# A change to a kernel

A Trainium2 kernel in Tile. Each change is traced through the code before it is run; then its result is given, and at the end why.

## The inputs

From the reference program:

~~~python
D_MODEL = 2048
BATCH = 1
SEQ = 256
DEPTH = 1
DEC_BATCH = 8
DEC_SEQ = 4
PAST_LEN = 2048
PAGE_SIZE = 128
EXPAND = 2
D_MIX = EXPAND * D_MODEL
D_RET = D_MIX // 2
D_RWKV = D_MIX - D_RET
RET_HEADS = 8
RET_HEAD_DIM = D_RET // RET_HEADS
RWKV_HEAD_DIM = 64
RWKV_HEADS = D_RWKV // RWKV_HEAD_DIM
DECAY_LORA = max(32, int(round(1.8 * math.sqrt(D_RWKV) / 32)) * 32)
A_LORA = DECAY_LORA
RET_CHUNK = 128
ROPE_THETA = 10000.0
NORM_EPS = 1e-6
GN_EPS = 1e-5
RWKV_GN_EPS = 64e-5
RET_Q = 0
RET_K = RET_Q + D_RET
RET_V = RET_K + D_RET
RET_G = RET_V + D_RET
RW_R = RET_G + D_RET
RW_K = RW_R + D_RWKV
RW_V = RW_K + D_RWKV
RW_G = RW_V + D_RWKV
RW_WD = RW_G + D_RWKV
RW_AD = RW_WD + DECAY_LORA
N_IN = RW_AD + A_LORA
N_SHIFT = 3 * D_RWKV + DECAY_LORA + A_LORA
kernel_name = 'hymba_retention_rwkv7_adaln_step'
_first_inputs = setup_inputs
_narrow_inputs = setup_inputs
~~~

The reference program's inputs, by name, type and shape:

~~~text
x_prompt: float32 [1, 256, 2048]
x_sample: float32 [8, 4, 2048]
c_prompt: float32 [1, 2048]
c_sample: float32 [8, 2048]
state_ret: float32 [1, 8, 8, 256, 256]
state_rwkv: float32 [1, 8, 32, 64, 64]
state_shift: float32 [1, 8, 2048]
norm_w: float32 [1, 2048]
w_ada: float32 [1, 2048, 6144]
b_ada: float32 [1, 6144]
w_in: float32 [1, 2048, 16576]
mu_shift: float32 [1, 6336]
w0_decay: float32 [1, 2048]
w2_decay: float32 [1, 96, 2048]
a0: float32 [1, 2048]
a2: float32 [1, 96, 2048]
k_k: float32 [1, 2048]
k_a: float32 [1, 2048]
r_k: float32 [1, 32, 64]
ln_x_w: float32 [1, 2048]
ln_x_b: float32 [1, 2048]
w_out: float32 [1, 4096, 2048]
final_norm_w: float32 [2048]
~~~

## The kernel

This version passes the check below. Parts that the changes do not touch are left out, as marked.

~~~python
import math
from contextlib import ExitStack
import numpy as np
import concourse.bass as bass
import concourse.tile as tile
from concourse import mybir
from concourse._compat import with_exitstack
F32 = mybir.dt.float32
F32R = mybir.dt.float32r
AF = mybir.ActivationFunctionType
ALU = mybir.AluOpType
AX = mybir.AxisListType
PSUM = bass.MemoryType.PSUM
P = 128
D = 2048
KT = D // P
TP = 256
NB = 8
TS = 4
NS = NB * TS
NR = TP + NS
C_PREV = 0
C_PR = NB
C_SM = NB + TP
NH = NB + NR
RH = 8
WH = 32
LORA = 96
C_SHIFT = (8192, 10240, 12288)
C_RWG = 14336
C_LORA = 16384
CH = 32
HB = CH // 2
NC = TP // CH
LAMBDA = math.exp(-0.5)
def _consts():
# ... lines 37 to 39 left out
    def add(name, a):
        a = np.asarray(a, np.float32)
        full = np.zeros((P, int(np.prod(a.shape[1:]))), np.float32)
        full[: a.shape[0]] = a.reshape(a.shape[0], -1)
        parts.append((name, full))
    inv = (10000.0 ** (-np.arange(P) / P)).astype(np.float32)
    pos = np.concatenate([np.arange(TP), np.tile(2048 + np.arange(TS), NB)]).astype(np.float32)
# ... lines 47 to 52 left out
    same = (s // TS) == (t // TS)
# ... lines 54 to 67 left out
    live = (p % 32) < 8
# ... lines 69 to 85 left out
CONSTS, CW = _consts()
CFIRST = CW["cos"][0]
GAM = [1.0 - 2.0 ** (-5.0 - h) for h in range(RH)]
@with_exitstack
def tile_hybrid_step(
    ctx: ExitStack,
    tc: tile.TileContext,
    x_prompt, x_sample, c_prompt, c_sample, state_ret, state_rwkv, state_shift,
    norm_w, w_ada, b_ada, w_in, mu_shift, w0_decay, w2_decay, a0, a2, k_k, k_a,
    r_k, ln_x_w, ln_x_b, w_out, final_norm_w, consts,
    y_prompt, y_sample, ret_p, rwkv_p, shift_p, ret_s, rwkv_s, shift_s,
):
    nc = tc.nc
    load = nc.sync.dma_start
    store = nc.sync.dma_start
    MUL, ADD, SUB = ALU.mult, ALU.add, ALU.subtract
    ctx.enter_context(tc.manual_schedule())
    cp = ctx.enter_context(tc.tile_pool(name="cp", bufs=1))
    wp = ctx.enter_context(tc.tile_pool(name="wp", bufs=1))
    pacc = ctx.enter_context(tc.tile_pool(name="pacc", bufs=3, space=PSUM))
    ptp = ctx.enter_context(tc.tile_pool(name="ptp", bufs=3, space=PSUM))
    pch = ctx.enter_context(tc.tile_pool(name="pch", bufs=2, space=PSUM))
    yp = ctx.enter_context(tc.tile_pool(name="yp", bufs=1))
    mx = ctx.enter_context(tc.tile_pool(name="mx", bufs=1))
    rw_ctx = ctx.enter_context(ExitStack())
    rwp = rw_ctx.enter_context(tc.tile_pool(name="rw", bufs=1))
    hp_ctx = ctx.enter_context(ExitStack())
    hp_ = hp_ctx.enter_context(tc.tile_pool(name="hp", bufs=1, side="right"))
    def tps(name):
        return ptp.tile([P, 512], F32, tag="tp", name=name)
    def mm(out, lhsT, rhs, start=True, stop=True):
        T.matmul(out, lhsT, rhs, start=start, stop=stop)
    def tt(eng, out, in0, in1, op):
        eng.tensor_tensor(out=out, in0=in0, in1=in1, op=op)
    def stt(out, in0, scalar, in1, op0, op1):
        V.scalar_tensor_tensor(out=out, in0=in0, scalar=scalar, in1=in1, op0=op0, op1=op1)
    def ts(eng, out, in0, s1, s2, op0, op1=None):
        if op1 is None:
            eng.tensor_scalar(out=out, in0=in0, scalar1=s1, scalar2=None, op0=op0)
        else:
            eng.tensor_scalar(out=out, in0=in0, scalar1=s1, scalar2=s2, op0=op0, op1=op1)
    def act(out, in_, func, scale=1.0, bias=0.0):
        S.activation(out=out, in_=in_, func=func, bias=bias, scale=scale)
    c9 = lambda t: t.rearrange("p (c t) -> p c t", t=CH)
    bb = lambda t: t.rearrange("p (b t) -> p b t", t=TS)
    r128 = lambda ap: ap.rearrange("a (n f) -> (a n) f", f=P)
    quad = lambda h, i: slice(64 * h + 32 * i, 64 * h + 32 * i + 32)
    hs2 = [slice(0, 64), slice(64, 128)]
    ha2 = [slice(0, 32), slice(64, 96)]
    cst0 = cp.tile([P, CFIRST], F32, name="cst0")
    cst1 = cp.tile([P, CONSTS.shape[1] - CFIRST], F32, name="cst1")
    def K(name):
        o, n = CW[name]
        return cst0[:, o:o + n] if o < CFIRST else cst1[:, o - CFIRST:o - CFIRST + n]
    idn = K("ident")
    y = yp.tile([P, 32, NR], F32, name="y")
    yf = y.rearrange("p a b -> p (a b)")
    pt1 = cp.tile([P, P], F32, name="pt1")
    pt2 = cp.tile([P, 96], F32, name="pt2")
    der = cp.tile([P, 48 + 64], F32, name="der")
    modG = cp.tile([P, KT, 9], F32, name="modG")
    modS = rwp.tile([P, 32, 9], F32, tag="on", name="modS")
    cT = cp.tile([P, 9 * KT + 32], F32, name="cT")
    nhalf = cp.tile([P, 18], F32, name="nhalf")
    mul = cp.tile([LORA, 4], F32, name="mul")
    twd = cp.tile([LORA, NR], F32, name="twd")
    tad = cp.tile([LORA, NR], F32, name="tad")
    HS = rwp.tile([P, KT, 9], F32, tag="itmp", name="HS")
    Hhi = hp_.tile([P, KT, NH], F32R, name="Hhi")
    Hlo = hp_.tile([P, KT, NH], F32R, name="Hlo")
    class Ctx:
        def __init__(self):
            self.done, self.urgent, self.dep = {}, False, 0.0
        def ready(self):
            return max(self.done.values(), default=0.0)
    clk = {"PE": 0.0, "DVE": 0.0, "ACT": 0.0, "POOL": 0.0, "DMA": 0.0}
    cur = [Ctx()]
    LAT = 0.2
    SAME = 0.12
    def account(eng, cost):
        c = cur[0]
        t = max([clk[eng], clk["PE"]] + [v if e != eng else v - LAT + c.dep for e, v in c.done.items() if eng != "PE"])
        clk[eng] = t + cost
        if eng == "PE":
            recent.append((t, cost * weight[0]))
        c.done[eng] = t + cost + LAT
    def free(ap):
        n = 1
        for d in ap.shape[1:]:
            n *= d
        return n
    small, weight = [False], [1.0]
    def c_pe(name, a, k):
        n, m, kk = free(a[0]), a[0].shape[0], a[1].shape[0]
        switch = 0.08 if small[0] and n >= 256 else 0.0
        small[0] = n < 128
# ... lines 182 to 190 left out
    def c_dve(name, a, k):
        if name == "scalar_tensor_tensor" and not isinstance(k["scalar"], float):
            return (free(k["out"]) / 0.96 + 128) * 1e-3
        return (free(k["in_"] if name == "tensor_reduce" else a[1] if name == "bn_stats" else (k["out"] if "out" in k else a[0])) / 0.96 + 62) * 1e-3
    def c_act(name, a, k):
        return (free(k["out"] if "out" in k else a[0]) * 0.94 + 100) * 1e-3
    def c_pool(name, a, k):
        n = free(k["out"] if "out" in k else a[0])
        if k.get("op") == ALU.pow:
            pow_end[0] = max(clk["POOL"], cur[0].ready()) + n * 0.182
        return (n * (182 if k.get("op", k.get("op0")) == ALU.pow else 2.2) + 70) * 1e-3
    class Eng:
        def __init__(self, name, e, cost):
            self.name, self.e, self.cost = name, e, cost
        def __getattr__(self, n):
            f = getattr(self.e, n)
            def g(*a, **k):
                account(self.name, self.cost(n, a, k))
                return f(*a, **k)
            return g
    V, S = Eng("DVE", nc.vector, c_dve), Eng("ACT", nc.scalar, c_act)
    G, T = Eng("POOL", nc.gpsimd, c_pool), Eng("PE", nc.tensor, c_pe)
    active, flags = [], {}
    pow_end = [0.0]
    IY = 1
    SP = 99
    SPC = 1.2
    BM = 0.8
    PM = 1.5
    def pool_free():
        return max(clk["POOL"], pow_end[0] + PM)
    LIM = {"DVE": 2, "ACT": 2}
    EARLY = 0.4
    SOON = 1.5
    def spawn(gen, delay=0):
        active.append([gen, Ctx(), clk["PE"] + 0.7 * delay])
    THR = 0
    WIN = 3.4
    recent = []
    def load_of_pe():
        since = clk["PE"] - WIN
        while recent and recent[0][0] < since:
            recent.pop(0)
        return sum(c for _, c in recent) / WIN
    def tick(all_=False):
        for item in sorted(active, key=lambda i: not i[1].urgent):
            now = clk["PE"]
            if not all_ and load_of_pe() < THR:
                break
            if max(item[1].ready(), item[2]) > now + EARLY:
                continue
            if not item[1].urgent and any(clk[e] > now + LIM[e] for e in LIM):
                continue
            old, cur[0] = cur[0], item[1]
# ... lines 245 to 248 left out
            cur[0] = old
    def flag(name):
        flags[name] = cur[0].ready()
    def wait(*names):
        while not all(n in flags for n in names):
            yield
        cur[0].done["flag"] = max(flags[n] for n in names)
        yield
    def pace(us=0.7):
        cur[0].done["DMA"] = clk["PE"] + us
        yield
    def dma(us):
        clk["DMA"] = max(clk["DMA"], clk["PE"]) + us
        return clk["DMA"] + 2.2
    def drain(*names):
        n0 = 0
        while not all(n in flags for n in names):
            tick(True)
            clk["PE"] += 0.2
            n0 += 1
            assert n0 < 20000, (names, [(i[0].__name__, i[0].gi_frame.f_lineno) for i in active], sorted(map(str, flags)))
    RAW, SPL, AHEAD, GR = 6, 4, 3, 3
    blocks = []
    PB = 0.3
    VC = 1.0
    HOL = 0
    SLK = 1
    ADA_TAGS = ("b4", "vkt", "s0b", "s0b", "AR", "BKt", "SC", "BK", "UV", "XR")
    class Block:
        def __init__(self, src, slots, after=None, before=None, is_split=True, width=512):
            self.src, self.slots, self.after = src, slots, ({} if after is None else after)
            self.before, self.is_split, self.width = before, is_split, width
            self.raw = self.hi = self.lo = None
            self.step, self.free, self.ticks, self.tag, self.at = 0, 1e9, 1, None, (0, 2)
        def load(self):
            if self.tag is None:
                self.raw = wp.tile([P, 512], F32, tag="raw", name="raw", bufs=RAW)
            else:
                self.raw = mx.tile([P, 1024], F32, tag=self.tag, name="raw", bufs=ADA_TAGS.count(self.tag))
            k = self.src.shape[0] // P
            load(out=self.raw[:, :self.width].rearrange("p (k c) -> p k c", k=k),
                 in_=self.src.rearrange("(k p) c -> p k c", p=P))
            self.there = dma(self.width * 1.43e-3)
        def prep(self, step, slack=False):
            self.step = step + 1
            if not self.is_split:
                return
            a = slice(0, self.width)
            old, cur[0] = cur[0], Ctx()
            if step == 0:
                self.hi = wp.tile([P, 512], F32R, tag="hi", name="whi", bufs=SPL)
                S.copy(self.hi[:, a], self.raw[:, a])
            else:
                self.lo = wp.tile([P, 512], F32R, tag="lo", name="wlo", bufs=SPL)
                pool = clk["DVE"] > clk["PE"] + VC and pool_free() < clk["PE"] + PB
                tt(G if pool else V, self.lo[:, a], self.raw[:, a], self.hi[:, a].bitcast(F32), SUB)
                self.free = cur[0].ready()
            cur[0] = old
    def wblocks(src, ncol, kgroups, widths, rhs, n, evacs, before=None, spare=None, kc=2, merge=True):
        accs = [None] * len(widths)
        out = []
        last = len(kgroups) - 1
        for ki, k0 in enumerate(kgroups):
            slots, after = [], {}
            blk = Block(src[k0 * P:(k0 + kc) * P], slots, after, before if ki == 0 else None, width=kc * ncol)
            mine = [[(blk, k0 + k2, j, k2, kind) for k2 in range(kc) for kind in (0, 1)] +
                    [(blk, k0 + k2, j, k2, 2) for k2 in range(kc)] for j in range(len(widths))]
            if len(widths) == 1:
                seq, blk.at = mine[0], (0, 2)
            elif ki == 0 and merge:
                held, seq, blk.at = mine[1], mine[0], (0, 1)
            elif ki == 1 and merge:
                seq, blk.at = mine[0] + held + mine[1], (4, 5)
            else:
                seq, blk.at = mine[0] + mine[1], (0, 2)
            def slot(part, ki=ki):
                for b, k, j, k2, kind in part:
                    w, o = widths[j], sum(widths[:j])
                    first = k == kgroups[0] and kind == 0
                    if first:
                        pool, tag = {"ch": (pch, "ch"), "tp": (ptp, "tp")}.get(spare[j] if spare else "", (pacc, "acc"))
                        accs[j] = pool.tile([P, 512], F32, tag=tag, name="acc2" if spare else "acc")
                    a = slice(k2 * ncol + o, k2 * ncol + o + w)
                    rh, rl = rhs(k)
                    mm(accs[j][:w, :n], (b.lo if kind == 2 else b.hi)[:, a], rl if kind == 1 else rh,
                       start=first, stop=(ki == last and k2 == kc - 1 and kind == 2))
            for i in range(0, len(seq), GR):
                slots.append(lambda part=seq[i:i + GR], slot=slot: slot(part))
            if ki == last:
                for j in range(len(widths)):
                    after[(3 * kc // GR) * (j + 1) - 1] = (lambda j=j: evacs(j, accs[j]))
            out.append(blk)
        return out
    loaded = [0]
    ring = {}
    def feed(n):
        while loaded[0] < n:
            b = blocks[loaded[0]]
            q, lim = ring.setdefault(b.tag, []), RAW if b.tag is None else ADA_TAGS.count(b.tag)
            if len(q) >= lim and q[-lim].free > clk["PE"] + HOL:
                break
            q.append(b)
            b.load()
            loaded[0] += 1
    def go(final=False):
        i = go.pos
        n = len(blocks)
        while i < n:
            if not final and i + 16 > n:
                break
            feed(n)
            b = blocks[i]
            while b.step < 2:
                b.prep(b.step)
            clk["PE"] = max(clk["PE"], b.there)
            if b.before:
                b.before()
            m = len(b.slots)
            for s in range(m):
                b.slots[s]()
                if s in b.after:
                    old, cur[0] = cur[0], Ctx()
                    cur[0].done["PE"] = clk["PE"] + LAT
                    b.after[s]()
                    cur[0] = old
                t, left = i + 1, AHEAD
                while t < n and (not blocks[t].is_split or blocks[t].step == 2):
                    left -= blocks[t].is_split
                    t += 1
                if (t < n and blocks[t].raw is not None and (left > 1 or left == 1 and s in b.at) and
                        blocks[t].there < clk["PE"] + SOON):
                    blocks[t].prep(blocks[t].step, left <= SLK)
                if s == m - 1:
                    b.free = min(b.free, clk["PE"] + LAT)
                feed(n)
                for _ in range(b.ticks):
                    tick()
# ... lines 386 to 389 left out
    def ada_blocks(n):
        out, box = [], {}
        per = 4 if n < 16 else 2
        nb = KT // per
        for kb in range(nb):
            blk = Block(w_ada[0, kb * per * P:(kb + 1) * per * P, n * 256:(n + 1) * 256], [], {}, None, False,
                        per * 256)
            if n < 16:
                blk.tag = ADA_TAGS[ada_tag[0] % len(ADA_TAGS)]
                ada_tag[0] += 1
            def slot(kb=kb, blk=blk):
                k0 = per * kb
                if k0 == 0 or per == 2 and kb % 2 == 0:
                    box["ps"] = tps("adaps")
                ps = box["ps"]
                for k in range(k0, k0 + per):
                    mm(ps[32 * (k % 4):32 * (k % 4) + 32, 0:256], cT[:, 9 * k:9 * k + 32],
                       blk.raw[:, (k - k0) * 256:(k - k0 + 1) * 256],
                       start=(k < 4 or per == 2), stop=(k >= KT - 4 or per == 2))
                old, cur[0] = cur[0], Ctx()
                cur[0].done["PE"] = clk["PE"] + LAT
                if kb == (1 if per == 2 else nb - 1):
                    if ada_done:
                        drain(ada_done[-1])
                    ada_done.append(("ada", n))
                    box["sb"] = mx.tile([P, 256], F32, tag="adasb", name="adasb")
                    S.copy(box["sb"], ps[:, 0:256])
                elif per == 2 and kb % 2 == 1:
                    tt(V, box["sb"], ps[:, 0:256], box["sb"], ADD)
                if kb == nb - 1:
                    spawn(fin(cur[0].ready()))
                cur[0] = old
            blk.slots.append(slot)
            blk.ticks = (kb % 2) if per == 2 else 4 if kb == nb - 1 else 0
            out.append(blk)
        def fin(t):
            cur[0].done["sb"] = t
            yield
            ps2 = tps("adat")
            for f in range(2):
                mm(ps2[:, 16 * f:16 * f + 9], box["sb"][:, f * P:(f + 1) * P], K("selada"))
            src = ps2[:, 0:32].rearrange("p (f i) -> p f i", f=2)[:, :, 0:9]
            bia = pt1[:, 2 * n:2 * n + 2].unsqueeze(2).to_broadcast([P, 2, 9])
            dst = modS[:, 2 * n:2 * n + 2, :] if n < 16 else modG[:, 2 * n - 32:2 * n - 30, :]
            if n // 8 == 1:
                stt(dst, src, 1.0, bia, ADD, ADD)
                nw = pt1[:, 48 + 2 * (n - 8):50 + 2 * (n - 8)].unsqueeze(2).to_broadcast([P, 2, 9])
                tt(V, dst, dst, nw, MUL)
            else:
                tt(V, dst, src, bia, ADD)
            flag(("ada", n))
        return out
    c9h = [mx.tile([9, 1024], F32, tag=t, name="c9") for t in ("AR", "BKt")]
    ada0 = ada_blocks(0)
    blocks.extend(ada0)
    feed(1)
    for i in range(2):
        load(out=c9h[i][0:1, :], in_=c_prompt[:, i * 1024:(i + 1) * 1024])
        load(out=c9h[i][1:9, :], in_=c_sample[:, i * 1024:(i + 1) * 1024])
    load(out=cst0, in_=consts[:, 0:CFIRST])
    pr1 = mx.tile([P, P], F32, tag="kf", name="pr1")
    pr2 = mx.tile([96, P], F32, tag="khi", name="pr2")
    xt = [yf[:, 0:D], yf[:, D:2 * D]]
    xs, ssr = yf[0:NS, 2 * D:3 * D], yf[0:NB, 3 * D:4 * D]
    feed(2)
    load(out=pr1[0:48, :], in_=r128(b_ada))
    load(out=pr1[48:64, :], in_=r128(norm_w))
    feed(3)
    load(out=pr1[64:112, :], in_=r128(mu_shift[:, 0:3 * D]))
    load(out=pr1[112:128, :], in_=r128(w0_decay))
    feed(4)
    rows = [(pr2[16 * i:16 * i + 16, :], r128(a))
            for i, a in enumerate((a0, k_k, k_a, r_k.rearrange("a h d -> a (h d)"), ln_x_w, ln_x_b))]
    for i in range(2):
        load(out=xt[i], in_=x_prompt[0, i * P:(i + 1) * P, :])
        for o, a in rows[3 * i:3 * i + 3]:
            load(out=o, in_=a)
    load(out=xs, in_=x_sample.rearrange("b t d -> (b t) d"))
    load(out=ssr, in_=state_shift[0])
    load(out=mul[:, 0:2], in_=mu_shift[:, 3 * D:].rearrange("a (j p) -> p (a j)", p=LORA))
    G.memset(nhalf, -0.5)
    V.memset(cT[:, 9 * KT:], 0.0)
    for i in range(2):
        th = mx.tile([9, 1024], F32, tag="SC", name="th")
        act(th, c9h[i], AF.Tanh, scale=0.5)
        stt(c9h[i], th, 1.0, c9h[i], ADD, MUL)
    ps = tps("cps")
    for k in range(KT):
        T.transpose(ps[:, 16 * k:16 * k + 9], c9h[k // 8][:, k % 8 * P:(k % 8 + 1) * P], idn[0:9, 0:9])
    act(cT[:, 0:9 * KT].rearrange("p (k i) -> p k i", i=9), ps[:, 0:256].rearrange("p (k i) -> p k i", k=KT)[:, :, 0:9], AF.Copy, scale=0.5)
    ps = tps("pps")
    T.transpose(ps[:, 0:P], pr1, idn)
    V.tensor_copy(pt1, ps[:, 0:P])
    ts(V, der[:, 0:48], pt1[:, 64:112], -1.0, 1.0, MUL, ADD)
    ts(V, der[:, 48:64], pt1[:, 112:128], 0.5, None, MUL)
    st = cp.tile([P, 4], F32, name="st")
    st2 = cp.tile([P, 4], F32, name="st2")
    G.memset(st, 1.0)
    G.memset(st2, 1.0)
    for i, a in enumerate((xt[0], xt[1], xs)):
        n = a.shape[0]
        for hh, acc in enumerate((st, st2)):
            junk = mx.tile([P, 1024], F32, tag="BK" if hh else "UV", name="junk")
            S.activation(out=junk[:n], in_=a[:, hh * 1024:(hh + 1) * 1024], func=AF.Square, accum_out=acc[:n, i:i + 1])
    tt(G, st, st, st2, ADD)
    ts(G, st, st, 1.0 / D, 1e-6, MUL, ADD)
    tt(G, st, st, nhalf[:, 0:4], ALU.pow)
    for i, a in enumerate((xt[0], xt[1], xs)):
        ts(V, a, a, st[:a.shape[0], i:i + 1], None, MUL)
    ps = tps("pps2")
    T.transpose(ps[:, 0:96], pr2, idn[0:96, 0:96])
    V.tensor_copy(pt2, ps[:, 0:96])
    ts(V, der[:, 64:80], pt2[:, 0:16], 0.5, None, MUL)
    ts(V, der[:, 80:96], pt2[:, 32:48], 0.5, None, MUL)
    ts(V, der[:, 96:112], pt2[:, 32:48], -0.5, 1.0, MUL, ADD)
    ts(V, mul[:, 2:4], mul[:, 0:2], -1.0, 1.0, MUL, ADD)
    def hnorm(k):
        f = slice(k * P, (k + 1) * P)
        ps = tps("hps")
        T.transpose(ps[:, C_PR:C_PR + P], xt[0][:, f], idn)
        T.transpose(ps[:, C_PR + P:C_PR + 2 * P], xt[1][:, f], idn)
        T.transpose(ps[:, C_SM:C_SM + NS], xs[:, f], idn[0:NS, 0:NS])
        T.transpose(ps[:, 0:NB], ssr[:, f], idn[0:NB, 0:NB])
        hf = rwp.tile([P, NH], F32, tag="wc", name="hf", bufs=2)
        S.copy(hf[:, 0:NB], ps[:, 0:NB])
        ts(V, hf[:, C_PR:C_SM], ps[:, C_PR:C_SM], modS[:, 16 + k, 0:1], modS[:, k, 0:1], MUL, ADD)
        sv = bb(hf[:, C_SM:])
        tt(V, sv, bb(ps[:, C_SM:C_SM + NS]), modS[:, 16 + k, 1:9].unsqueeze(2).to_broadcast([P, NB, TS]), MUL)
        tt(V, sv, sv, modS[:, k, 1:9].unsqueeze(2).to_broadcast([P, NB, TS]), ADD)
        S.copy(Hhi[:, k, :], hf)
        tt(V, Hlo[:, k, :], hf, Hhi[:, k, :].bitcast(F32), SUB)
        G.tensor_copy(HS[:, k, 0:1], hf[:, C_SM - 1:C_SM])
        G.tensor_copy(HS[:, k, 1:9], sv[:, :, TS - 1])
    def h_gen(k):
        yield from wait(("ada", k // 2), ("ada", 8 + k // 2))
        hnorm(k)
        yield
        flag(("h", k))
    def mixed(acc, dst, w, mu, omu):
        act(dst[:w], acc[:w, C_PR:NH], AF.Identity, scale=omu)
        stt(dst[:w, 1:TP], acc[:w, C_PR:C_SM - 1], mu, dst[:w, 1:TP], MUL, ADD)
        dv, sv = bb(dst[:w, TP:NR]), bb(acc[:w, C_SM:NH])
        stt(dv[:, :, 1:TS], sv[:, :, 0:TS - 1], mu, dv[:, :, 1:TS], MUL, ADD)
        stt(dv[:, :, 0], acc[:w, 0:NB], mu, dv[:, :, 0], MUL, ADD)
    def w_tile(name, tag="wc"):
        return rwp.tile([P, NH], F32, tag=tag, name=name, bufs=2)[:, 0:NR]
    def silu2(dst, ps):
        t = w_tile("sgt")
        act(t, ps, AF.Tanh, scale=0.5)
        act(dst, ps, AF.Copy, scale=0.5)
        stt(dst, t, 1.0, dst, ADD, MUL)
    shift_rhs = lambda k: (Hhi[:, k, :], Hlo[:, k, :])
    plain_rhs = lambda k: (Hhi[:, k, C_PR:NH], Hlo[:, k, C_PR:NH])
    KG = tuple(range(0, KT, 2))
    def in_group(c0, shift, evacs, before=None, ncol=256, widths=(P, P), spare=None, merge=True):
        return wblocks(w_in[0, :, c0:c0 + ncol], ncol, KG, widths, shift_rhs if shift else plain_rhs,
                       NH if shift else NR, evacs, before, spare, merge=merge)
    def lora_evac(j, acc):
        dst = (twd, tad)[j]
        mixed(acc, dst, LORA, mul[:, j:j + 1], mul[:, 2 + j:3 + j])
        if j == 0:
            act(twd, twd, AF.Tanh)
        else:
            flag("lora")
    eps_ = []
    for i in range(2):
        ep = rwp.tile([P, NC, 33], F32, name=f"ep{i}")
        es = rwp.tile([P, NB, 5], F32, name=f"es{i}")
        V.memset(ep[:, :, 0:1], 1.0)
        V.memset(es[:, :, 0:1], 1.0)
        eps_.append((ep, es))
    keep = rwp.tile([P, NR], F32, name="keep")
    V.memset(keep, 1.0)
    V.memset(keep[:, 0:TP:CH], 0.0)
    V.memset(keep[:, TP:NR:TS], 0.0)
    def shift_gen():
        for g in range(4):
            ps = tps("shp")
            for i in range(4):
                T.transpose(ps[0:9, i * P:(i + 1) * P], HS[:, 4 * g + i, :], idn)
            so = mx.tile([9, 512], F32, tag="b4", name="sho")
            S.copy(so, ps[0:9, :])
            yield
            store(out=shift_p[0, :, g * 512:(g + 1) * 512], in_=so[0:1, :])
            store(out=shift_s[0, :, g * 512:(g + 1) * 512], in_=so[1:9, :])
            yield
    def rwkv_blocks(q):
        f0 = 256 * q
        PT = [2 * q, 2 * q + 1]
        B = {"q": q}
        col = lambda a, b: (lambda p: a[:, b + PT[p]:b + PT[p] + 1])
        w0h, a0h, kah, kaq = col(der, 48), col(der, 64), col(der, 80), col(der, 96)
        kkc, rkc, lnw, lnb = col(pt2, 16), col(pt2, 48), col(pt2, 64), col(pt2, 80)
        yd = lambda p: y[:, 16 + PT[p], :]
        sg = y[:, 2 * q:2 * q + 2, :]
        r = y[:, 16 + 2 * q:18 + 2 * q, :]
        def before():
            if q > 0:
                drain(("bk", q - 1))
            B["w2"] = w2 = rwp.tile([LORA, 2, 256], F32, tag="w2", name="w2")
            load(out=w2[:, 0, :], in_=w2_decay[0, :, f0:f0 + 256])
            load(out=w2[:, 1, :], in_=a2[0, :, f0:f0 + 256])
            B["w2t"] = clk["PE"] + 6.0
            B["em"] = rwp.tile([P, 2, NR], F32, tag="em", name="em")
            B["ta"] = rwp.tile([P, 2, NR], F32, tag="ta", name="ta")
            B["dec"] = [rwp.tile([P, 16], F32, tag=f"dec{p}", name="dec", bufs=2) for p in range(2)]
            spawn(lora_gen(), 4)
            spawn(main_gen())
        def load_state():
            spawn(state_gen())
        def state_gen():
            if q > 0:
                yield from wait(("out", q - 1, 0), ("out", q - 1, 1))
            B["s0r"] = []
            for p in range(2):
                s0r = rwp.tile([P, NB, 2, 32], F32, tag=f"s0r{p}", name="s0r")
                for h in range(2):
                    for kh in range(2):
                        for vh in range(2):
                            load(out=s0r[64 * h + 32 * kh:64 * h + 32 * kh + 32, :, vh, :],
                                 in_=state_rwkv[0, :, 2 * PT[p] + h, 32 * vh:32 * vh + 32,
                                                32 * kh:32 * kh + 32].rearrange("b v k -> v b k"))
                            t = dma(0.19)
                            yield from pace()
                B["s0r"].append(s0r)
            cur[0].done["DMA"] = t
            yield
            flag(("s0r", q))
        def evac(what):
            def f(j, acc):
                if what == "g":
                    silu2(sg[:, j, :], acc[:, :NR])
                else:
                    i = "rkv".index(what)
                    if what != "r" and j == 0:
                        if q > 0:
                            drain(("bps", q - 1))
                        B[what + "w"] = rwp.tile([P, 2, NR], F32, tag=what + "w", name=what + "w")
                    dst = r[:, j, :] if what == "r" else B[what + "w"][:, j, :]
                    ti = 16 * i + PT[j]
                    mixed(acc, dst, P, pt1[:, 64 + ti:65 + ti], der[:, ti:ti + 1])
                if j == 1:
                    flag((what, q))
            return f
        def lora_gen():
            w2, em, ta = B["w2"], B["em"], B["ta"]
            cur[0].done["DMA"] = B["w2t"]
            yield
            yield from wait("lora")
            if q > 0:
                yield from wait(("bps", q - 1))
            t1s = []
            for p in range(2):
                zps = tps("zps")
                mm(zps[:, 0:NR], w2[:, 0, p * P:(p + 1) * P], twd)
                t1 = w_tile("t1", "wb")
                act(t1, zps[:, 0:NR], AF.Tanh, scale=0.5, bias=w0h(p))
                t1s.append(t1)
                yield
                aps = tps("aps")
                mm(aps[:, 0:NR], w2[:, 1, p * P:(p + 1) * P], tad)
                act(ta[:, p], aps[:, 0:NR], AF.Tanh, scale=0.5, bias=a0h(p))
                yield
            for p in range(2):
                ep, es = eps_[p]
                t1, la = t1s[p], w_tile("la")
                ts(V, t1, t1, 1.0, None, ADD)
                V.tensor_tensor_scan(out=la, data0=keep, data1=t1, initial=0.0, op0=MUL, op1=ADD)
                yield
                act(ep[:, :, 1:33], c9(la[:, 0:TP]), AF.Exp, scale=-0.5 * LAMBDA)
                act(es[:, :, 1:5], bb(la[:, TP:NR]), AF.Exp, scale=-0.5 * LAMBDA)
                act(em[:, p], la, AF.Exp, scale=0.5 * LAMBDA)
                yield
                V.tensor_copy(B["dec"][p][:, 0:8], ep[:, :, 32])
                V.tensor_copy(B["dec"][p][:, 8:16], es[:, :, 4])
            flag(("la", q))
        def main_gen():
            em, ta = B["em"], B["ta"]
            yield from wait(("k", q))
            kw = B["kw"]
            yield
# ... lines 671 to 673 left out
            for p in range(2):
                sq = w_tile("sq", "wa")
                act(sq, kw[:, p], AF.Square, scale=kkc(p))
                sqs.append(sq)
            yield
            yield from head_sum(sqs, lambda p: sqs[p], True)
            kkn = sqs
            for p in range(2):
                stt(kkn[p], kw[:, p], kkc(p), kkn[p], MUL, MUL)
            yield
            yield from wait(("la", q))
            if q > 0:
                yield from wait(("ops", q - 1))
            AR = mx.tile([P, 2, 9, 2, CH], F32, tag="AR", name="AR")
            for p in range(2):
                ep, es = eps_[p]
                stt(AR[:, p, 0:8, 0, :], c9(kkn[p][:, 0:TP]), -1.0, ep[:, :, 0:32], MUL, MUL)
                stt(bb(AR[:, p, 8, 0, :]), bb(kkn[p][:, TP:NR]), -1.0, es[:, :, 0:4], MUL, MUL)
                yield
            kps = []
            for p in range(2):
                kp = w_tile("kp", "wb")
                act(kp, ta[:, p], AF.Identity, scale=kah(p), bias=kaq(p))
                stt(ta[:, p], ta[:, p], 1.0, kkn[p], ADD, MUL)
                kps.append(kp)
                yield
                tt(V, kp, kp, kw[:, p], MUL)
            yield from wait(("r", q))
            for p in range(2):
                ep, es = eps_[p]
                tt(V, AR[:, p, 0:8, 1, :], c9(r[:, p, 0:TP]), ep[:, :, 1:33], MUL)
                tt(V, bb(AR[:, p, 8, 1, :]), bb(r[:, p, TP:NR]), es[:, :, 1:5], MUL)
                yield
            BK = mx.tile([P, 2, 9, 2, CH], F32, tag="BK", name="BK")
            for p in range(2):
                stt(BK[:, p, :, 0, :], c9(ta[:, p]), 0.5, c9(em[:, p]), MUL, MUL)
                tt(V, BK[:, p, :, 1, :], c9(kps[p]), c9(em[:, p]), MUL)
                yield
                stt(kps[p], r[:, p], rkc(p), kps[p], MUL, MUL)
            flag(("bk", q))
            BKt = mx.tile([P, 2, 9, 64], F32, tag="BKt", name="BKt")
            SC = mx.tile([P, 2, 9, 64], F32, tag="SC", name="SC")
            UV = mx.tile([P, 2, 9, 64], F32, tag="UV", name="UV")
# ... lines 717 to 729 left out
            B["zt"] = mx.tile([P, 1056], F32, tag="b4", name="zt")
            spawn(inv_gen(), 1)
            spawn(turn_gen(BK, BKt))
            yield from wait(("v", q))
            spawn(bonus_gen(kps))
            vw = B["vw"]
# ... lines 736 to 741 left out
            if q > 0:
                yield from wait(("xr", q - 1))
            XR = mx.tile([P, 2, 9, 64], F32, tag="XR", name="XR")
            B["XR"] = XR
            for p in range(2):
# ... lines 747 to 754 left out
                yield from pace(SPC)
            yield from wait(("inv", q), ("bkt", q))
            spawn(sample_gen(), 2)
            yield from chain_gen()
            yield from wait(("smp", q), ("bps", q))
            yield from out_gen()
        def head_sum(src, dst, norm=False):
            hsum = rwp.tile([P, 2, 9], F32, tag="hsum", name="hsum")
            hsh = rwp.tile([P, 2, 9], F32, tag="hsh", name="hsh")
            for p in range(2):
                tq = rwp.tile([P, NR], F32, tag="tq", name="tq")
# ... lines 766 to 777 left out
        def bonus_gen(kps):
            vw = B["vw"]
            yield from head_sum(kps, lambda p: yd(p))
            for p in range(2):
                tt(V, yd(p), yd(p), vw[:, p], MUL)
                yield
            flag(("bps", q))
        def turn_gen(BK, BKt):
            for a in range(2):
                V.transpose(BKt[:, :, :, 32 * a:32 * a + 32], BK[:, :, :, a, :])
                yield
            for h in range(2):
                low, high = BKt[quad(h, 0), :, :, 32:64], BKt[quad(h, 1), :, :, 0:32]
                sw = B["zt"][96:128, 0:576].rearrange("t (p c k) -> t p c k", p=2, c=9)
                S.copy(sw, low)
                S.copy(low, high)
                S.copy(high, sw)
                yield
            flag(("bkt", q))
        def inv_gen():
            SC = B["SC"]
# ... lines 799 to 807 left out
            itmp = rwp.tile([P, 256], F32, tag="itmp", name="itmp")
# ... lines 809 to 829 left out
            B["WT"] = WT = rwp.tile([P, 2, NC, CH], F32, tag="WT", name="WT")
            MR = rwp.tile([P, 2 * NC, HB], F32, tag="MR", name="MR")
# ... lines 832 to 854 left out
        def chain_gen():
# ... lines 856 to 858 left out
            chs = [pch.tile([P, 512], F32, tag="ch", name="ch") for p in range(2)]
            for c in range(NC):
# ... lines 861 to 872 left out
                for p in range(2):
                    for h in hs2:
                        mm(chs[p][h, 128:192], BKt[h, p, c, :], UV[h, p, c, :])
                    sn = rwp.tile([P, 64], F32, tag=f"S{p}", name=f"S{p}", bufs=2)
# ... lines 877 to 882 left out
                    if c < NC - 1:
                        sp = rwp.tile([P, 64], F32, tag=f"SP{p}", name=f"SP{p}")
# ... lines 885 to 888 left out
            for p in range(2):
                so = rwp.tile([P, 64], F32, tag=f"SP{p}", name="so")
# ... lines 891 to 894 left out
        def so_gen(sos):
            for p in range(2):
                for h in range(2):
                    for kh in range(2):
                        store(out=rwkv_p[0, 0, 2 * PT[p] + h, :, 32 * kh:32 * kh + 32].rearrange(
                                  "(vh vl) k -> vl vh k", vl=32),
                              in_=sos[p][64 * h + 32 * kh:64 * h + 32 * kh + 32, :].rearrange(
                                  "p (vh k) -> p vh k", k=32))
                        yield from pace()
        def state_out(p, s0r):
            for h in range(2):
                for kh in range(2):
                    for vh in range(2):
                        store(out=rwkv_s[0, :, 2 * PT[p] + h, 32 * vh:32 * vh + 32,
                                         32 * kh:32 * kh + 32].rearrange("b v k -> v b k"),
                              in_=s0r[64 * h + 32 * kh:64 * h + 32 * kh + 32, :, vh, :])
                        dma(0.19)
                        yield from pace()
            flag(("out", q, p))
        def sample_gen():
            AR, BKt, SC, UV, XR, dec = B["AR"], B["BKt"], B["SC"], B["UV"], B["XR"], B["dec"]
            yield from wait(("s0r", q))
            bm = K("bmask").unsqueeze(2).to_broadcast([P, NB, 64])
            fl = lambda t: t.rearrange("p b v -> p (b v)")
            for p in range(2):
                s0r = B["s0r"][p]
                s0u = mx.tile([P, 2, NB, 64], F32, tag="b4", name="s0u")
# ... lines 922 to 928 left out
                xs_ = rwp.tile([P, 64], F32, tag="bst", name="xs")
# ... lines 930 to 955 left out
        def out_gen():
            SC, UV, XR = B["SC"], B["UV"], B["XR"]
            bst = rwp.tile([P, 18, 6], F32, tag="bst", name="bst")
            gst = rwp.tile([P, 3, 18], F32, tag="gst", name="gst")
# ... lines 960 to 987 left out
            for p in range(2):
                o = XR[:, p]
                tt(V, o, o, gst[:, 2, 9 * p:9 * p + 9].unsqueeze(2).to_broadcast([P, 9, 64]), MUL)
                on = rwp.tile([P, NR], F32, tag="on", name="on")
# ... lines 992 to 1008 left out
    def rtile(shape, tag, bufs=1, dt=F32):
        return mx.tile(shape, dt, tag=tag, name=tag, bufs=bufs)
# ... lines 1011 to 1014 left out
    def ret_blocks(h):
        f0 = 256 * h
        B = {}
        halves = {}
        cs, sn = K("cos"), K("sin")
        def rot(i):
            def f(j, acc):
                if j == 0:
                    after_prev("ret")
# ... lines 1024 to 1033 left out
            return f
        def vev(j, acc):
            if j == 0:
                after_prev("reto")
                B["v"] = rtile([P, 2, NR], "vT")
            S.copy(B["v"][:, j], acc[:, :NR])
            if j == 1:
                flag(("rv", h))
        def gev(j, acc):
            if j == 0:
                after_prev("ret")
                B["g"] = rtile([P, 2, NR], "sgr")
            silu2(B["g"][:, j], acc[:, :NR])
            if j == 1:
                flag(("rg", h))
        def before():
            spawn(mix())
        def after_prev(what):
            if h > 0:
                drain((what, h - 1))
        def mix():
            dj, kdc, eps = K("dj"), K("kd"), K("eps")
            djs, kds, hl = K("djs"), K("kds"), K("hl")
            if h > 0:
                yield from wait(("ret", h - 1))
            S0, there = {}, {}
            def load_s0(i):
                r, x = divmod(i, 2)
                S0[i] = rtile([P, 2, 2, 256], "s0b", 2)
                for gi in range(2):
                    load(out=S0[i][:, gi], in_=state_ret[0, 4 * x + 2 * gi + r, h].rearrange("(dt d) e -> d dt e", d=P))
                there[i] = dma(1.46)
            def next_s0(g, t):
                cur[0].done["DMA"] = t
                yield
                load_s0(g)
            load_s0(0)
            load_s0(1)
            yield from wait(("rv", h))
            q, k, vT = B[0], B[1], B["v"]
            cur[0].urgent = False
# ... lines 1075 to 1078 left out
            def rep(t, dt):
                return t[:, dt, TP:NR].rearrange("p (b t) -> p b t", t=4).unsqueeze(2).to_broadcast([P, NB, 4, 4])
            kvr = rtile([P, 2, 2, P], "kv4")
# ... lines 1082 to 1118 left out
            vf = rtile([P, 256], "vf")
# ... lines 1120 to 1124 left out
            def norm1(*ii):
                for i in ii:
                    V.bn_stats(stats[:, i], on[i])
                    V.bn_aggr(mv[:, i], stats[:, i])
                yield
                a, n = slice(ii[0], ii[-1] + 1), len(ii)
                tt(G, rs[:, a, 0], mv[:, a, 1], eps[:, 3 * h + ii[0]:3 * h + ii[0] + n], ADD)
                tt(G, rs[:, a, 0], rs[:, a, 0], nhalf[:, 0:n], ALU.pow)
                for i in ii:
                    ts(G, rs[:, i, 1:2], mv[:, i, 0:1], rs[:, i, 0:1], -1.0, MUL, MUL)
            def norm2(i):
                act(on[i], on[i], AF.Identity, scale=rs[:, i, 0:1], bias=rs[:, i, 1:2])
# ... lines 1137 to 1158 left out
            vhi = rtile([P, 256], "vhi", dt=F32R)
            kv4 = rtile([P, 3, 256], "kv4", dt=F32R)
# ... lines 1161 to 1210 left out
            yield
            yield from wait(("rg", h), ("rw", h))
            sg = B["g"]
            for et in range(2):
# ... lines 1215 to 1241 left out
    NT = 24
    gate = [b for n in range(16, NT) for b in ada_blocks(n)]
    def with_gate(unit, every=10):
        for i, b in enumerate(unit):
            blocks.append(b)
            if gate and i % every == 0:
                blocks.extend((gate.pop(0), gate.pop(0)))
# ... lines 1249 to 1251 left out
    O = {}
    def split_pair(i, pool=False):
        k0 = korder[i]
        hi, lo = O[i]
        S.copy(hi, y[:, k0:k0 + 2])
        yield
        tt(G if pool else V, lo, y[:, k0:k0 + 2], hi.bitcast(F32), SUB)
        yield
        flag(("ys", k0))
    def first_split():
        yield from wait(("bkt", 7))
        pair = mx.tile([P, 2, 2, NR], F32R, tag="BK", name="ypair")
        O[0] = (pair[:, 0], pair[:, 1])
        yield from split_pair(0)
    late_g = []
    CUT = 24
# ... lines 1268 to 1276 left out
    def out_pool(first, n):
        p2 = ctx.enter_context(tc.tile_pool(name=f"p2{first}", bufs=1, side="right" if first == 1 else "left",
                                            reuse_waits="tile"))
        for i in range(first, first + n):
            O[i] = tuple(p2.tile([P, 2, NR], F32R, name=f"y{part}{i}") for part in ("hi", "lo"))
    def out_before():
        hp_ctx.close()
        out_pool(1, 8)
        spawn(split_gen())
        tick()
    def split_gen():
        cur[0].urgent = True
        for i in range(1, 16):
            if i == 9:
                yield from wait(("rw", 7))
                rw_ctx.close()
                out_pool(9, 7)
            if korder[i] == 14:
                yield from wait(("ret", 7))
            yield from split_pair(i, i % SP == SP - 1)
        load(out=xv[0], in_=x_prompt[0, 0:P, :])
        load(out=xv[1], in_=x_prompt[0, P:TP, :])
        load(out=xv[2], in_=x_sample.rearrange("b t d -> (b t) d"))
        load(out=fw, in_=final_norm_w.rearrange("(a d) -> a d", a=1).to_broadcast([P, D]))
# ... lines 1301 to 1303 left out
    sst = mx.tile([P, 3, KT], F32, tag="adasb", name="sst")
    G.memset(sst, 0.0)
    def out_evac(o0):
        def f(j, acc):
            o = o0 + j
            drain(("ada", 16 + o // 2))
            yt = mx.tile([P, NR], F32, tag=f"rot{o % 2}", name="yt")
            act(yt[:, 0:TP], acc[:, 0:TP], AF.Copy, scale=modG[:, o, 0:1])
            tt(V, bb(yt[:, TP:NR]), bb(acc[:, TP:NR]),
               modG[:, o, 1:9].unsqueeze(2).to_broadcast([P, NB, TS]), MUL)
            spawn(out_gen2(o, yt), 3)
        return f
    def out_gen2(o, yt):
        f = slice(o * P, (o + 1) * P)
        yield from wait("xv")
        ps = tps("otp")
        T.transpose(ps[:, 0:P], yt[:, 0:P], idn)
        T.transpose(ps[:, P:2 * P], yt[:, P:2 * P], idn)
        T.transpose(ps[0:NS, 2 * P:3 * P], yt[:, TP:NR], idn)
        jk = mx.tile([P, 3, P], F32, tag="vT" if o % 2 else "sgr", name="jk")
# ... lines 1324 to 1334 left out
    def out_group(o0, n, kg, kc, before=None):
        return wblocks(w_out[0, :, o0 * P:(o0 + n) * P], n * P, kg, (P,) * n, y_rhs, NR, out_evac(o0), before, kc=kc)
# ... lines 1337 to 1339 left out
        b.before = (lambda old=old, k0=k0: (old() if old else None, drain(("ys", k0))))
# ... lines 1341 to 1354 left out
    rr = mx.tile([P, 3], F32, name="rr")
    V.tensor_reduce(out=rr, in_=sst, op=ALU.add, axis=AX.X)
# ... lines 1357 to 1360 left out
        for hh in range(2):
# ... lines 1362 to 1367 left out
_INS = ['x_prompt', 'x_sample', 'c_prompt', 'c_sample', 'state_ret', 'state_rwkv', 'state_shift',
        'norm_w', 'w_ada', 'b_ada', 'w_in', 'mu_shift', 'w0_decay', 'w2_decay', 'a0', 'a2', 'k_k',
        'k_a', 'r_k', 'ln_x_w', 'ln_x_b', 'w_out', 'final_norm_w']
_OUTS = [((1, 256, 2048), 'float32'), ((8, 4, 2048), 'float32'), ((1, 1, 8, 256, 256), 'float32'),
         ((1, 1, 32, 64, 64), 'float32'), ((1, 1, 2048), 'float32'), ((1, 8, 8, 256, 256), 'float32'),
         ((1, 8, 32, 64, 64), 'float32'), ((1, 8, 2048), 'float32')]
def kernel(**inputs):
# ... lines 1375 to 1379 left out
    for name, a in named:
        arrays[f"in_{name}_dram"] = a
        args.append(nc.dram_tensor(f"in_{name}_dram", a.shape, mybir.dt.from_np(a.dtype), kind="ExternalInput").ap())
    for i, (shape, dtype) in enumerate(_OUTS):
        dt = mybir.dt.from_np(np.dtype(dtype))
        args.append(nc.dram_tensor(f"out_{i}_dram", shape, dt, kind="ExternalOutput").ap())
# ... lines 1386 to 1390 left out
~~~

## The check

Each version is built for the chip and then run in the instruction-level simulator with its race detector on. The run must end, and the outputs must be finite and agree with the reference within bounds. A version can fail by a data race, a semaphore race, a deadlock, NaN or inf, wrong values, a read of memory that it has not written, or a refusal by the build. The simulator fills memory that was never written with NaN and refuses most reads of bytes that still belong to an earlier tile. Tile gives a tile its slot at its first write; tiles of one tag take their slots in the order in which the code first writes them, while other ready work may be reordered; a deadlock over slots is found when the kernel is built. The race detector takes semaphore waits and drains, with what follows from them, as order. Queue order serves between TensorE's matmuls and transposes, except in the row-tile case below; on another engine it does not order a compute instruction's write after an earlier compute instruction's read, whatever the distance. It also counts as data races, when nothing orders them, two engines on one PSUM bank and 32-partition quadrant, reads included; two matmuls from different row tiles of one tiling mode into one bank and quadrant; and two Pool instructions in which different Q7 cores both read or both write the same 16 partitions, the cores being counted from each operand's start partition. A wait on an engine's compute instruction covers its earlier compute instructions. Most reads of SBUF or PSUM bytes last written under another tensor's name are refused, padding included.

## Change 1, to the kernel above

~~~diff
--- before.py
+++ after.py
@@ -267,7 +267,7 @@
             clk["PE"] += 0.2
             n0 += 1
             assert n0 < 20000, (names, [(i[0].__name__, i[0].gi_frame.f_lineno) for i in active], sorted(map(str, flags)))
-    RAW, SPL, AHEAD, GR = 6, 4, 3, 3
+    RAW, SPL, AHEAD, GR = 5, 4, 3, 3
     blocks = []
     PB = 0.3
     VC = 1.0
@@ -299,7 +299,7 @@
                 self.hi = wp.tile([P, 512], F32R, tag="hi", name="whi", bufs=SPL)
                 S.copy(self.hi[:, a], self.raw[:, a])
             else:
-                self.lo = wp.tile([P, 512], F32R, tag="lo", name="wlo", bufs=SPL)
+                self.lo = wp.tile([P, 512], F32R, tag="lo", name="wlo", bufs=SPL - 1)
                 pool = clk["DVE"] > clk["PE"] + VC and pool_free() < clk["PE"] + PB
                 tt(G if pool else V, self.lo[:, a], self.raw[:, a], self.hi[:, a].bitcast(F32), SUB)
                 self.free = cur[0].ready()
~~~

### Trace

1. Hunks.
 - Hunk 1: `RAW` goes 6 -> 5. It sets `bufs=RAW` of tag "raw" in pool `wp` and `lim` in `feed`.
 - Hunk 2: the "lo" tile in `prep` gets `bufs=SPL - 1`, 4 -> 3. Tag "hi" keeps 4. `AHEAD` stays 3.
 - No shape, PSUM bank or operand changes, and SBUF use shrinks: 2 KiB per partition for raw, 2 KiB for lo.

2. Raw ring. Could a load be traced before the old raw's readers? `if len(q) >= lim and q[-lim].free > clk["PE"] + HOL: break` holds the load back. `free` is 1e9 until `self.free = cur[0].ready()` after the subtraction, or `b.free = min(...)` after the last slot. With `lim` = 5 the load of raw n is traced only after the copy and subtraction of n-5. For unsplit blocks, it follows that block's matmuls.

3. Could `feed` break and leave `b.raw` None when `go` reaches block i? Its slot comes from block i-5 of that ring, at least four blocks behind and long prepared; its `free` lies well before the PE clock. Lookahead to i+3 needs raw i-2 finished, which it is. Closed by the `free` test.

4. Lo ring, lookahead. At block i, `t, left = i + 1, AHEAD`, and `left -= blocks[t].is_split` for each prepared block. With i+1 and i+2 ready, left = 1 and t = i+3. `left == 1 and s in b.at` then prepares i+3: hi at the first slot of `at`, lo at the second. So lo(i+3) is traced while block i is current. Lo tiles i, i+1, i+2, i+3 are four. Three slots exist, so lo(i+3) must take the slot of lo(i). Is lo(i) finished by then?

5. Middle block, two widths, kc = 2. Each `mine[j]` has 6 entries: four of kinds 0 and 1, then two of kind 2. `seq` has 12 entries; GR = 3 gives slots 0..3. Slot 1 holds the lo reads for j = 0. Slot 3 holds entries 9, 10, 11, the last two being `b.lo` reads for j = 1. `blk.at = (0, 2)`: hi(i+3) follows slot 0, lo(i+3) follows slot 2. Slot 3, with two reads of lo(i), is traced after the write that needs its slot.

6. First block of a merged group (ki = 0): `seq` is `mine[0]`, two slots, `at = (0, 1)`. The `held` half runs in block ki = 1 as entries 6..11 of 18, its lo reads at entries 10 and 11, slot 3. The lo write of block 3 follows slot 1 of block 0, yet lo(0) is read through slot 3 of block 1. Here the write leads the last reader by a whole block of ticks.

7. Block ki = 1: `at = (4, 5)`; lo(4) follows slot 5, and needs lo(1), whose last reads are at entries 16 and 17, slot 5. This one closes. With four slots, steps 5 and 6 also close: lo(i+3) takes the slot of lo(i-1), and for i = ki 1, lo(0) is finished by slot 3. The last block of a group is like step 5, so the fault recurs on most blocks.

8. Does lookahead really reach left = 1? The gate is `blocks[t].there < clk["PE"] + SOON`. A 512-wide load costs 512 * 1.43e-3 = 0.73 µs, while a block has 12 matmuls of about 290 columns, so loads run ahead of PE. The first split blocks follow unsplit ada blocks, during which three split blocks can already be prepared. Nothing printed keeps lookahead at two.

9. Consequence. The kernel runs under `tc.manual_schedule()`, so instructions keep their traced order. The write of lo(i+3) on DVE (or Pool) waits for the release of lo(i), which needs all its readers, including slot 3. Between them stand `feed(n)` and `tick()`, whose generators put V work behind the blocked subtraction and PE work ahead of slot 3, e.g. `hnorm` transposes needing "tp" slots that V readers must release. PE then waits on DVE, and DVE on PE. In traced order alone, the slot is asked for before the instruction that frees it.

10. Could it be a race or stale read instead? Tile gives the slot only after release, so the write is never let through early; the outcome is a wait rather than an overlap. Part of `tick` is left out, but the order of slot 2, prep, slot 3 is printed.

11. Forecast: the raw change holds. The lo ring is one short of AHEAD + 1 = 4; the first such request, at the first merged group, precedes the release it needs. A slot deadlock found at build is expected.

Verdict before the run: it deadlocks (chance of passing: 6 in 100).

### Result

The version deadlocked.

~~~text
DeadlockException: Deadlock detected!
Tile wlo_2623 (needed by I-2624, InstTensorTensor from kernel.py::209) is waiting for a slot of tag 'lo' of pool 'wp' (bufs=3); all of that tag's slots are held by wlo_2500, wlo_2520, wlo_2573.
Tile raw_2659 (needed by I-2660, InstDMACopy from kernel.py::289) is waiting for a slot of tag 'raw' (without tag= or offset=, a tile's tag is its name) of pool 'wp' (bufs=5); all of that tag's slots are held by raw_2515, raw_2641, raw_2653, raw_2655, raw_2657.
If the tiles on a line above must be live at the same time, raise bufs= for their tag or give some of them another tag.
  line 1386, in kernel: with tile.TileContext(nc) as tc:
~~~

## Trying a fix

Step 6's early request is `wlo_2623`: three slots hold `wlo_2500`, `wlo_2520`, `wlo_2573`. `raw_2659` likely waits behind I-2624's read of `raw_2515`. A repair must make lookahead fit three slots; `AHEAD` = 2 does, keeping both reductions, whereas `bufs=SPL` would undo one.

~~~diff
--- before.py
+++ after.py
@@ -268,5 +268,5 @@
             n0 += 1
             assert n0 < 20000, (names, [(i[0].__name__, i[0].gi_frame.f_lineno) for i in active], sorted(map(str, flags)))
-    RAW, SPL, AHEAD, GR = 5, 4, 3, 3
+    RAW, SPL, AHEAD, GR = 5, 4, 2, 3
     blocks = []
     PB = 0.3
~~~

Within block i at most lo(i+2) is requested, which needs lo(i-1), already read. In the merged pair, lo(2) needs nothing held, and lo(3) comes at slot 4 or 5 of block 1, after lo(0)'s last read in slot 3. Gate blocks between them add no third split block of lookahead. The new risk is that modelled clocks shift, so generators interleave differently and some subtractions may move between DVE and Pool; a hidden slot order fault there seems unlikely. Chance of passing: 86 in 100.

The patched version passed the check.

The run confirms that five raw and three lo slots pass with `AHEAD` = 2; the patched version was not run on a chip. It cures the fault for the check, giving up the third block of lookahead and leaving tag "hi" with a slot that it likely no longer needs. "Step 6's early request is `wlo_2623`" is not proven: no printed id names its block. Neither reduction was run without the other.

## Why change 1 failed

The deciding rule comes from the check: a tile takes its slot at its first write, and tiles of one tag are first written in code order. A write traced before the last read of the tile whose slot it needs can therefore block. Before the change the fourth lo slot kept the request safe: lo(i+3) replaced lo(i-1), whose reads had all been traced.

On a chip. The build stops while the instructions are being ordered, so no program exists and nothing reaches a chip.

The trace in hindsight. Step 5 is enough to show the early request, with step 4's count of four live lo tiles against three slots; the deadlock also needs the leg from PE back to DVE that step 9 names. Step 6 has one loose phrase: the write leads "by a whole block of ticks". The last read is in slot 3 of block 1's six slots, so four slots are traced from the write through that read, which is the length of a middle block but not of block 1. Step 9 is a guess in two places: what `tc.manual_schedule()` keeps, and the `hnorm` example for the leg from PE back to DVE. Neither the printed code nor the message shows that leg. In step 11 "at the first merged group" stays open, since no printed id ties the blocked tile to a block. The patched version keeps `RAW` = 5 and passes, which agrees with step 3, though at a shallower lookahead than step 3 considered.

To carry over. When a ring of tiles filled by lookahead is shrunk, count the tiles requested by the deepest prefetch, and compare the trace position of that request with the last read of the oldest tile, held-over reads included.
